# A change to a kernel

A Trainium2 kernel in Tile for eight cores. Each change is traced through the code before it is run; then its result is given, and at the end why.

## The inputs

From the reference program:

~~~python
D_MODEL = 2048
BATCH = 1
SEQ = 256
DEPTH = 2
EPS = 1e-6
A_WIDTH = D_MODEL // 2
A_BLOCKS = 8
A_BLOCK = A_WIDTH // A_BLOCKS
A_CONV = 4
LRU_C = 8.0
B_WIDTH = D_MODEL // 2
B_HEAD = 64
B_HEADS = B_WIDTH // B_HEAD
B_DECAY_RANK = 64
B_AAA_RANK = 64
B_GATE_RANK = 160
B_PROJ = 3 * B_WIDTH + B_DECAY_RANK + B_AAA_RANK + B_GATE_RANK
B_SPLITS = (B_WIDTH, 2 * B_WIDTH, 3 * B_WIDTH, 3 * B_WIDTH + B_DECAY_RANK, 3 * B_WIDTH + B_DECAY_RANK + B_AAA_RANK)
B_LN_EPS = 64e-5
EVEN_IN = 2 * A_WIDTH + B_PROJ
C_WIDTH = 2 * D_MODEL
C_HEADS = 8
C_HEAD = C_WIDTH // C_HEADS
C_QKV_BLOCK = 4
C_CONV = 4
C_CHUNK = 64
D_FF = 5632
FFN_CONV = 3
N_EVEN = (DEPTH + 1) // 2
N_ODD = DEPTH // 2
kernel_name = 'hybrid_rglru_rwkv7_mlstm_convffn'
~~~

The reference program's inputs, by name, type and shape, before any split over the cores:

~~~text
x: bfloat16 [1, 256, 2048]
even_norm: bfloat16 [1, 2048]
even_w_in: bfloat16 [1, 2048, 5408]
a_conv_w: bfloat16 [1, 4, 1024]
a_conv_b: bfloat16 [1, 1024]
a_w_r: bfloat16 [1, 8, 128, 128]
a_b_r: bfloat16 [1, 1024]
a_w_i: bfloat16 [1, 8, 128, 128]
a_b_i: bfloat16 [1, 1024]
a_lambda: bfloat16 [1, 1024]
b_mu: bfloat16 [1, 3360]
b_w0: bfloat16 [1, 1024]
b_w_up: bfloat16 [1, 64, 1024]
b_a0: bfloat16 [1, 1024]
b_a_up: bfloat16 [1, 64, 1024]
b_g_up: bfloat16 [1, 160, 1024]
b_k_k: bfloat16 [1, 1024]
b_k_a: bfloat16 [1, 1024]
b_r_k: bfloat16 [1, 16, 64]
b_ln_w: bfloat16 [1, 1024]
b_ln_b: bfloat16 [1, 1024]
even_w_out: bfloat16 [1, 2048, 2048]
odd_norm: bfloat16 [1, 2048]
odd_w_in: bfloat16 [1, 2048, 8192]
c_conv_w: bfloat16 [1, 4, 4096]
c_conv_b: bfloat16 [1, 4096]
c_w_q: bfloat16 [1, 1024, 4, 4]
c_w_k: bfloat16 [1, 1024, 4, 4]
c_w_v: bfloat16 [1, 1024, 4, 4]
c_w_if: bfloat16 [1, 3, 4096, 16]
c_b_if: bfloat16 [1, 16]
c_ln_w: bfloat16 [1, 4096]
c_skip: bfloat16 [1, 4096]
odd_w_out: bfloat16 [1, 4096, 2048]
ffn_norm: bfloat16 [2, 2048]
ffn_w_gate: bfloat16 [2, 2048, 5632]
ffn_w_up: bfloat16 [2, 2048, 5632]
ffn_conv_w: bfloat16 [2, 3, 5632]
ffn_conv_b: bfloat16 [2, 5632]
ffn_w_down: bfloat16 [2, 5632, 2048]
final_norm: bfloat16 [2048]
~~~

## The kernel

This version passes the check below. Parts that the changes do not touch are left out, as marked.

~~~python
from contextlib import ExitStack
import concourse.bass as bass
from concourse import mybir
from concourse.masks import make_identity
BF = mybir.dt.bfloat16
F32 = mybir.dt.float32
A = mybir.AluOpType
AF = mybir.ActivationFunctionType
ALL = ("core_a", "core_b", "hbm")
G8 = [list(range(8))]
DECAY = 0.6065306597126334
def input_shard_spec():
# ... lines 13 to 26 left out
class K:
    def __init__(self, tc, ins, outs):
        self.tc, self.nc, self.ins, self.out = tc, tc.nc, ins, outs[0]
# ... lines 30 to 39 left out
    def constants(self, P):
# ... lines 41 to 43 left out
        nc.gpsimd.affine_select(out=self.sel4[:], in_=self.sel4[:], pattern=[[-4, 32]], compare_op=A.is_ge, fill=0.0,
                                base=0, channel_multiplier=1)
        nc.gpsimd.affine_select(out=self.sel4[:], in_=self.sel4[:], pattern=[[4, 32]], compare_op=A.is_ge, fill=0.0,
# ... lines 47 to 65 left out
    def masks(self, P, behind):
# ... lines 67 to 69 left out
        i_ = nc.gpsimd.affine_select(out=self.tri[:], in_=self.tri[:], pattern=[[1, 128]],
                                compare_op=A.is_ge, fill=0.0, base=0, channel_multiplier=-1)
# ... lines 72 to 74 left out
        i_ = nc.gpsimd.affine_select(out=self.cmask[:], in_=self.cmask[:], pattern=[[1, 128]],
                                compare_op=A.is_ge, fill=-1e30, base=0, channel_multiplier=-1)
        self.after(i_, behind)
    def e_masks(self, E, behind):
        nc = self.nc
        V, Q = nc.vector, nc.gpsimd
# ... lines 81 to 86 left out
        for i in range(3):
            i_ = Q.affine_select(out=self.m3[:, i, :], in_=self.m3[:, i, :], pattern=[[1, 128]],
                                 compare_op=A.is_gt if i == 1 else A.is_ge, fill=0.0, base=0, channel_multiplier=-1)
# ... lines 90 to 92 left out
        i_ = Q.affine_select(out=low[:], in_=low[:], pattern=[[-1, 128]], compare_op=A.is_gt, fill=0.0, base=0,
# ... lines 94 to 97 left out
        for i, b in enumerate((2, 8, 32)):
            nb = 128 // b
            v = dg[:, i, :].rearrange("p (n b) -> p n b", n=nb)
            i_ = Q.affine_select(out=v, in_=v, pattern=[[-b, nb], [0, b]], compare_op=A.is_ge, fill=0.0, base=0,
                                 channel_multiplier=1)
            self.after(i_, behind)
            Q.affine_select(out=v, in_=v, pattern=[[b, nb], [0, b]], compare_op=A.is_ge, fill=0.0, base=b - 1,
                            channel_multiplier=-1)
        self.mT = E.tile([128, 1, 128], BF, name="mT")
        self.mL = E.tile([128, 4, 128], BF, name="mL")
        V.tensor_mul(out=self.mT[:, 0, :], in0=dg[:, 0, :], in1=self.m3[:, 1, :])
        V.tensor_copy(out=self.mL[:, 0, :], in_=dg[:, 0, :])
        for i in range(1, 4):
            V.tensor_sub(out=self.mL[:, i, :], in0=dg[:, i, :], in1=dg[:, i - 1, :])
        for i in range(4):
            V.tensor_mul(out=self.mL[:, i, :], in0=self.mL[:, i, :], in1=low[:])
    def rows_to_cols(self, P, rows, n, name):
        nc = self.nc
        ps = self.sm.tile([128, n], BF, name="pcol", tag="sm")
# ... lines 117 to 120 left out
    def load_params(self, P):
        nc, ins, pid = self.nc, self.ins, self.pidg
# ... lines 123 to 154 left out
        lora0 = self.lora0 = P.tile([128, 128], BF, name="lora0")
        nc.gpsimd.dma_start(out=lora0[0:64, :], in_=ins["b_w_up"][0])
        nc.gpsimd.dma_start(out=lora0[64:128, :], in_=ins["b_a_up"][0])
# ... lines 158 to 171 left out
        nc, ins = self.nc, self.ins
# ... lines 173 to 229 left out
    def even(self, P, E):
        nc, ins, tc = self.nc, self.ins, self.tc
        pid = self.pids
        mm, sm = self.mm, self.sm
        V, S, T, Q = nc.vector, nc.scalar, nc.tensor, nc.gpsimd
# ... lines 235 to 245 left out
        lora0 = self.lora0
# ... lines 247 to 252 left out
            for i in range(2):
                self.bulk(w4[q][:, :, 672 + i * 128:672 + (i + 1) * 128],
                          kp(w_in[0, ks, bass.ds(pid * 128 + i * 1024, 128)]))
        pw = sm.tile([128, 4, 128], F32, name="pw", tag="sm")
        self.warm(pw, 8)
        p0 = self.rows_to_cols(P, self.pr0, 17, "pc0")
        col = self.col
        dv = E.tile([128, 24], F32, name="dv")
        D = lambda i: dv[:, i:i + 1]
        lrp = E.tile([128, 64], F32, name="lrp")
        V.memset(lrp[:], 0.0)
        xw, ss = self.xw, E.tile([128, 1], F32, name="ss")
        junk = bf("junk", (128, 512))
        S.activation(out=junk[:], in_=xw[:], func=AF.Square, accum_out=ss[:])
        pt = sm.tile([128, 4, 128], BF, name="pt", tag="sm")
        for j in range(4):
            T.transpose(pt[:, j, :], xw[:, j * 128:(j + 1) * 128], self.idb[:])
        pss = sm.tile([128, 32], F32, name="pss", tag="sm")
        T.matmul(pss[:], ss[:].to_broadcast([128, 128]), self.sel4[:], start=True, stop=True)
        pw = sm.tile([128, 4, 128], F32, name="pw2", tag="sm")
        self.warm(pw, 4)
        rbo = E.tile([128, 32], F32, name="rbo")
        S.activation(out=rbo[:], in_=pss[:], func=AF.Ln, scale=1.0 / 2048, bias=self.rmseps[:, 0:1])
        rbi = S.activation(out=rbo[:], in_=rbo[:], func=AF.Exp, scale=-0.5)
        hg = E.tile([128, 16, 32], F32, name="hg")
        V.tensor_mul(out=hg[:].rearrange("p (s j) t -> p j s t", s=4),
                     in0=pt[:].rearrange("p j (t s) -> p j s t", s=4),
                     in1=p0[:, 0:16].rearrange("p (s j) -> p j s", s=4).unsqueeze(3).to_broadcast([128, 4, 4, 32]))
        hTo = bf("hTo", (128, 512))
        hTi = V.tensor_mul(out=hTo[:].rearrange("p (k t) -> p k t", k=16), in0=hg[:],
                     in1=rbo[:].unsqueeze(1).to_broadcast([128, 16, 32]))
        hT = self.W.tile([128, 8, 512], BF, name="hT", tag="oo1")
        self.gather(hT[:], hTo[:], "s0")
        lr0 = E.tile([128, 32], F32, name="lr0")
        pl0 = sm.tile([128, 32], F32, name="pl0", tag="sm")
        for kt in range(16):
            T.matmul(pl0[:], w4[kt // 4][:, kt % 4, 0:128], hTo[:, kt * 32:kt * 32 + 32], start=(kt == 0),
                     stop=(kt == 15))
        V.tensor_copy(out=lr0[:], in_=pl0[:])
        lrg0 = E.tile([128, 8, 32], F32, name="lrg0")
        self.gather(lrg0[:], lr0[:], "s1")
        plr = sm.tile([128, 2, 32], F32, name="plr", tag="sm")
        for b, n in enumerate((128, 32)):
            for kt in range(16):
                T.matmul(plr[0:n, b, :], w4[kt // 4][:, kt % 4, 128 + b * 128:128 + b * 128 + n],
                         hTo[:, kt * 32:kt * 32 + 32], start=(kt == 0 and b == 0), stop=(kt == 15),
                         skip_group_check=True)
        V.tensor_copy(out=lrp[:, 0:32], in_=plr[:, 0, :])
        rsp = V.tensor_copy(out=lrp[0:32, 32:64], in_=plr[0:32, 1, :])
        lrg = E.tile([128, 8, 64], F32, name="lrg")
        self.gather(lrg[:], lrp[:], "s0")
        self.e_masks(E, rsp)
        pc = self.rows_to_cols(P, self.pr1, self.pn1, "pc1")
        m0 = col["mur"]
        V.tensor_scalar(out=dv[:, 0:6], in0=pc[:, m0:m0 + 6], scalar1=-1.0, scalar2=1.0, op0=A.mult, op1=A.add)
        c1 = lambda k: pc[:, col[k]:col[k] + 1]
        for i, k in ((8, "b_w0"), (9, "b_a0"), (10, "b_k_a")):
            V.tensor_scalar_mul(D(i), c1(k), 0.5)
        V.tensor_scalar(out=D(11), in0=D(10), scalar1=-1.0, scalar2=1.0, op0=A.mult, op1=A.add)
        pw = sm.tile([128, 4, 128], F32, name="pw3", tag="sm")
        self.warm(pw, 4)
        lam = p0[:, 16:17]
        self.after(S.activation(out=D(12), in_=lam, func=AF.Abs), rbi)
        S.activation(out=D(13), in_=D(12), func=AF.Exp, scale=-1.0)
        S.activation(out=D(14), in_=D(13), func=AF.Ln, bias=1.0)
        S.activation(out=D(19), in_=D(14), func=AF.Tanh)
        V.tensor_scalar(out=D(15), in0=lam, scalar1=-1.0, scalar2=0.0, op0=A.mult, op1=A.max)
        V.tensor_add(out=D(16), in0=D(15), in1=D(14))
        V.tensor_scalar_mul(D(17), D(16), -4.0)
        V.tensor_scalar_mul(D(18), D(16), 4.0)
        self.masks(P, rsp)
        self.load_params2(P, E)
        self.load_wout()
        self.load_weights_a(P)
        V.memset(self.dn5[64:128, :], 0.0)
        def project(p, c0, k0=0, k1=16, behind=None):
            for kt in range(k0, k1):
                i_ = T.matmul(p.rearrange("p (r t) -> p r t", r=8), w4[kt // 4][:, kt % 4, c0:c0 + 128],
                              hT[:, :, kt * 32:kt * 32 + 32], start=(kt == 0), stop=(kt == 15))
                if behind is not None:
# ... lines 333 to 340 stand in the diff
            dst = t[0:n].rearrange("p (r t) -> p r t", r=8)
            i_ = S.activation(out=dst, in_=src, func=AF.Copy, scale=dv[0:n, mi:mi + 1])
            if behind is not None:
                self.after(i_, behind)
            mu = pc[0:n, m0 + mi:m0 + mi + 1]
            j_ = V.scalar_tensor_tensor(out=dst[:, :, 1:32], in0=src[:, :, 0:31], scalar=mu, in1=dst[:, :, 1:32],
                                        op0=A.mult, op1=A.add)
            if behind2 is not None:
                self.after(j_, behind2)
            j_ = V.scalar_tensor_tensor(out=dst[:, 1:8, 0], in0=src[:, 0:7, 31], scalar=mu, in1=dst[:, 1:8, 0],
                                        op0=A.mult, op1=A.add)
            if behind2 is not None:
                self.after(j_, behind2)
            return t
        def mix(name, ps, mi, n=128, behind=None, behind2=None):
            t = f32("mx_" + name)
            i_ = S.activation(out=t[0:n], in_=ps, func=AF.Copy, scale=dv[0:n, mi:mi + 1])
            if behind is not None:
                self.after(i_, behind)
            j_ = V.scalar_tensor_tensor(out=t[0:n, 1:256], in0=ps[:, 0:255], scalar=pc[0:n, m0 + mi:m0 + mi + 1],
                                        in1=t[0:n, 1:256], op0=A.mult, op1=A.add)
            if behind2 is not None:
                self.after(j_, behind2)
            return t
        v2 = lambda t: t[:].rearrange("p (c t) -> p c t", c=2)
        l0 = mixl("l0", 0, 3)
        lo0 = bf("lo0")
        S.activation(out=lo0[0:64], in_=l0[0:64], func=AF.Tanh)
        V.tensor_copy(out=lo0[64:128], in_=l0[64:128])
        zps = sm.tile([128, 256], F32, name="zps", tag="sm")
# ... lines 371 to 377 stand in the diff
        thw = f32("thw")
        S.activation(out=thw[:], in_=zps[:], func=AF.Tanh, scale=0.5, bias=D(8))
        tha = f32("tha")
        thai = S.activation(out=tha[:], in_=aps[:], func=AF.Tanh, scale=0.5, bias=D(9))
        lw = f32("lw")
        V.tensor_scalar(out=lw[:], in0=thw[:], scalar1=-0.5 * DECAY, scalar2=-0.5 * DECAY, op0=A.mult, op1=A.add)
        L = f32("L", (128, 257))
        V.memset(L[:, 0:1], 0.0)
        scan = V.tensor_tensor_scan(out=L[:, 1:257], data0=self.onesf[:, 0:1].to_broadcast([128, 256]), data1=lw[:],
                             initial=0.0, op0=A.mult, op1=A.add)
        nlm = f32("nlm", (128, 2))
        V.tensor_scalar_mul(nlm[:], L[:, 64:257:128], -1.0)
# ... lines 390 to 397 stand in the diff
        kne = f32("kne", (128, 2, 128), "lw2t")
        i_ = V.tensor_copy(out=kne[:].rearrange("p c (h k) -> p (c h) k", h=2),
                           in_=knt[:].rearrange("p c h -> p (c h)").unsqueeze(2).to_broadcast([128, 4, 64]))
        self.after(i_, scan)
        kn = sm.tile([128, 2, 128], F32, name="kn", tag="sm")
# ... lines 403 to 409 stand in the diff
        self.after(i_, knp)
        kfi = Q.tensor_mul(out=kf[:], in0=kf[:], in1=k[:])
        def pdma(out, in_):
            self.after(nc.gpsimd.dma_start(out=out, in_=in_), kfi)
        self.load_params_rest(kfi)
        gup0, gup1 = bf("gup0", (128, 128)), bf("gup1", (32, 128))
        wri = bf("wri", (128, 2, 128))
        pdma(wri[:, 0, :], ins["a_w_r"][0, 0])
        pdma(wri[:, 1, :], ins["a_w_i"][0, 0])
        pdma(gup0[:], ins["b_g_up"][0, 0:128, :])
        pdma(gup1[:], ins["b_g_up"][0, 128:160, :])
        self.yg = self.W.tile([128, 2, 8, 256], BF, name="yg", tag="oo0")
        xo = self.xo = P.tile([128, 2, 256], BF, name="xo")
        pdma(xo[:], x[0, :, bass.ds(self.pidg * 256, 256)].rearrange("(c p) f -> p c f", p=128))
        Ep = f32("Ep", (128, 2, 129))
        Em = f32("Em", (128, 2, 128))
        for c in range(2):
            S.activation(out=Ep[:, c, :], in_=L[:, c * 128:c * 128 + 129], func=AF.Exp, bias=nlm[:, c:c + 1])
            S.activation(out=Em[:, c, :], in_=L[:, c * 128 + 1:c * 128 + 129], func=AF.Exp, scale=-1.0,
                         bias=L[:, c * 128 + 64:c * 128 + 65])
        gm = f32("gm", (128, 1))
        gmi = S.activation(out=gm[:], in_=L[:, 192:193], func=AF.Exp, bias=nlm[:, 0:1])
        kk = f32("kk")
        V.scalar_tensor_tensor(out=kk[:], in0=k[:], scalar=c1("b_k_k"), in1=kn[:].rearrange("p c t -> p (c t)"),
                               op0=A.mult, op1=A.mult)
        AR = bf("AR", (128, 2, 2, 128))
        ari = V.scalar_tensor_tensor(out=AR[:, :, 0, :], in0=v2(kk), scalar=-1.0, in1=Ep[:, :, 0:128], op0=A.mult,
                               op1=A.mult)
        bt, kt_ = bf("bt", (128, 2, 128)), bf("ktl", (128, 2, 128))
        tb = f32("tb", (128, 256), "rbe")
        V.scalar_tensor_tensor(out=tb[:], in0=tha[:], scalar=1.0, in1=kk[:], op0=A.add, op1=A.mult)
        bti = V.scalar_tensor_tensor(out=bt[:], in0=v2(tb), scalar=0.5, in1=Em[:], op0=A.mult, op1=A.mult)
        V.tensor_mul(out=AR[:, :, 1, :], in0=v2(r), in1=Ep[:, :, 1:129])
        kti = V.tensor_mul(out=kt_[:], in0=v2(kf), in1=Em[:])
        self.after(kti, bti)
        l1 = mixl("l1", 1, 4, behind=gmi, behind2=kti)
        hs = [slice(0, 64), slice(64, 128)]
        graw = bf("graw", (128, 2, 2, 4, 128))
        glt = bf("glt", (128, 2, 2, 128))
        pg = {}
        for h in range(2):
            ps = sm.tile([128, 2, 128], F32, name="gramt", tag="sm")
            for c in range(2):
                T.matmul(ps[:, c, :], AR[hs[h], c, 0, :], bt[hs[h], c, :], start=True, stop=True)
            (S.copy if h == 0 else V.tensor_copy)(out=glt[:, h], in_=ps[:])
        for c in range(2):
            for h in range(2):
                ps = sm.tile([128, 2, 128], F32, name="gram", tag="sm")
                i_ = T.matmul(ps[:], bt[hs[h], c, :], AR[hs[h], c, :, :], start=True, stop=True)
                if h == 0:
# ... lines 460 to 466 stand in the diff
        loT = [bf(f"loT{c}", (128, 2, 3, 128)) for c in range(2)]
        lo = [bf(f"lo{c}", (128, 2, 3, 128)) for c in range(2)]
        def mbc(m, l):
            return m[:, l, :].unsqueeze(1).to_broadcast([128, 2, 128])
        for c in range(2):
            X = E.tile([128, 2, 128], BF, name=f"X{c}", bufs=2)
            XT = E.tile([128, 2, 128], BF, name=f"XT{c}", bufs=2)
            if c == 1:
                self.after(V.tensor_copy(out=graw[:, 1, 1, 0:2], in_=g11[:]), xti)
# ... lines 476 to 482 stand in the diff
        vb = bf("vb")
        for l in (1, 2):
            for c in range(2):
                Q.tensor_mul(out=lo[c][:, :, l, :], in0=glt[:, :, c, :], in1=mbc(self.mL, l + 1))
        pA = mm.tile([128, 2, 256], F32, name="pA", tag="pa", bufs=1)
        fills = [(pA[:, i, :], kt, 672 + i * 128, kt == 0 and i == 0) for kt in range(16) for i in range(2)]
        def fill(behind, n):
            for p, kt, c0, st in fills[0:n]:
                i_ = T.matmul(p.rearrange("p (r t) -> p r t", r=8), w4[kt // 4][:, kt % 4, c0:c0 + 128],
# ... lines 492 to 497 stand in the diff
            pT, pTT, Ts, TTs, S2s, Zs = [], [], [], [], [], []
            for c in range(2):
                a = sm.tile([128, 2, 128], F32, name="slT", tag="sm")
                b = sm.tile([128, 2, 128], F32, name="slTT", tag="sm")
                for h in range(2):
                    T.matmul(a[:, h, :], XTs[c][:, h, :], lo[c][:, h, l, :], start=True, stop=True)
                for h in range(2):
                    pe = T.matmul(b[:, h, :], lo[c][:, h, l, :], XTs[c][:, h, :], start=True, stop=True)
                Tc, TT = bf(f"T{c}", (128, 2, 128)), bf(f"TT{c}", (128, 2, 128))
                V.tensor_copy(out=Tc[:], in_=a[:])
                S.copy(out=TT[:], in_=b[:])
# ... lines 509 to 515 stand in the diff
                T.matmul(pri[:, 1, :], wri[:, 1, :], xcb[:], start=True, stop=True)
                thr, thi = f32("thr", (128, 256), "mx_l0"), f32("thi", (128, 256), "mx_l1")
                i_ = S.activation(out=thr[:], in_=pri[:, 0, :], func=AF.Tanh, scale=0.5, bias=D(6))
                self.after(i_, last)
                S.activation(out=thi[:], in_=pri[:, 1, :], func=AF.Tanh, scale=0.5, bias=D(7))
            for c in range(2):
                a = mm.tile([128, 2, 128], F32, name="slS", tag="pa" if c == 1 and l > 1 else "mm",
                            bufs=1 if c == 1 and l > 1 else 3)
                b = mm.tile([128, 2, 128], F32, name="slZ", tag="mm")
                T.matmul(b[:], self.idb[:], Xs[c][:], start=True, stop=False, skip_group_check=True)
                for h in range(2):
                    T.matmul(b[:, h, :], TTs[c][:, h, :], Xs[c][:, h, :], start=False, stop=True,
                             skip_group_check=True)
                T.matmul(a[:], self.idb[:], idb2, start=True, stop=False, skip_group_check=True)
                for h in range(2):
                    pe = T.matmul(a[:, h, :], Ts[c][:, h, :], TTs[c][:, h, :], start=False, stop=True,
                                  skip_group_check=True)
                S2, Z = bf(f"S2{c}", (128, 2, 128)), bf(f"Z{c}", (128, 2, 128))
                zi = S.copy(out=Z[:], in_=b[:])
                V.tensor_copy(out=S2[:], in_=a[:])
# ... lines 536 to 542 stand in the diff
                aa = f32("aa", (128, 256), "mx_l2")
                aai = S.activation(out=aa[:], in_=thr[:], func=AF.Exp, scale=D(17), bias=D(17))
                self.after(aai, zi)
                i_ = S.activation(out=g1[:], in_=g1[:], func=AF.Tanh, scale=0.7978845608028654)
                self.after(i_, aai)
                a2 = f32("a2", (128, 256), "rbe")
                V.tensor_mul(out=a2[:], in0=aa[:], in1=aa[:])
                V.scalar_tensor_tensor(out=a2[:], in0=a2[:], scalar=1.0, in1=tq[:], op0=A.add, op1=A.mult)
                V.tensor_scalar_max(a2[:], a2[:], 1e-19)
                ix = f32("ix", (128, 256), "lw2t")
                V.scalar_tensor_tensor(out=ix[:], in0=thi[:], scalar=1.0, in1=xc[:], op0=A.add, op1=A.mult)
                sqb = i_
                Q.tensor_scalar(out=g1[:], in0=g1[:], scalar1=1.0, scalar2=None, op0=A.add)
                Q.tensor_mul(out=g1[:], in0=g1[:], in1=ga[:])
            for c in range(2):
                XT = E.tile([128, 2, 128], BF, name=f"XT{c}", bufs=2)
                b = sm.tile([128, 2, 128], F32, name="slXT", tag="sm")
                for h in range(2):
                    T.matmul(b[:, h, :], Zs[c][:, h, :], S2s[c][:, h, :], start=True, stop=True)
                V.tensor_copy(out=XT[:], in_=b[:])
                if l < 2:
                    X = E.tile([128, 2, 128], BF, name=f"X{c}", bufs=2)
                    a = sm.tile([128, 2, 128], F32, name="slX", tag="sm")
                    for h in range(2):
                        pe = T.matmul(a[:, h, :], S2s[c][:, h, :], Zs[c][:, h, :], start=True, stop=True)
                    last = S.copy(out=X[:], in_=a[:])
# ... lines 569 to 585 stand in the diff
                for (sg, l, n) in ((sg0, l1, 128), (sg1, l2, 32)):
                    S.activation(out=l[0:n], in_=l[0:n], func=AF.Tanh, scale=0.5)
                    Q.tensor_scalar(out=sg[0:n], in0=l[0:n], scalar1=0.5, scalar2=0.5, op0=A.mult, op1=A.add)
                Gs = []
                for c in range(2):
                    g = bf(f"G{c}", (128, 2, 3, 128))
                    Q.tensor_mul(out=g[:, :, 1, :], in0=graw[:, c, :, 2, :], in1=mbc(self.m3, 1))
                    Q.tensor_mul(out=g[:, :, 0, :], in0=graw[:, c, :, 1, :], in1=mbc(self.m3, 0))
                    Q.tensor_mul(out=g[:, :, 2, :], in0=graw[:, c, :, 3, :], in1=mbc(self.m3, 2))
                    Gs.append(g)
                for j in range(4):
                    i_ = Q.tensor_scalar(out=adiag[:, j, :], in0=self.idb[:], scalar1=C("aconv", j), scalar2=None,
                                         op0=A.mult)
                    self.after(i_, vbi)
                rk0, rk = f32("rk0", (128, 256), "mx_k"), bf("rk")
                Q.tensor_mul(out=rk0[:], in0=r[:], in1=kf[:])
                Q.tensor_scalar(out=rk[:], in0=rk0[:], scalar1=C("b_r_k"), scalar2=None, op0=A.mult)
            if l == 1:
                S.copy(out=xb[:, 3:259], in_=pA[:, 0, :])
                ga = f32("ga")
                V.tensor_copy(out=ga[:], in_=pA[:, 1, :])
                pcv = mm.tile([128, 256], F32, name="pcv", tag="mm")
                for j in range(4):
                    T.matmul(pcv[:], adiag[:, j, :], xb[:, j:j + 256], start=(j == 0), stop=(j == 3))
                xcb, xc = bf("xcb"), f32("xc")
                S.activation(out=xcb[:], in_=pcv[:], func=AF.Identity, bias=C("a_conv_b"))
                S.activation(out=xc[:], in_=pcv[:], func=AF.Identity, bias=C("a_conv_b"))
                g1 = f32("g1", (128, 256), "lw")
                Q.tensor_mul(out=g1[:], in0=ga[:], in1=ga[:])
                Q.tensor_scalar(out=g1[:], in0=g1[:], scalar1=0.044715, scalar2=1.0, op0=A.mult, op1=A.add)
                Q.tensor_mul(out=g1[:], in0=g1[:], in1=ga[:])
                ps = sm.tile([128, 2, 128], BF, name="ptb", tag="sm")
                T.transpose(ps[:, 0, :], bt[:, 0, :], self.idb[:])
                T.transpose(ps[:, 1, :], kt_[:, 0, :], self.idb[:])
                BK = bf("BK", (128, 2, 128))
                S.copy(out=BK[:], in_=ps[:])
                ps = sm.tile([128, 128], BF, name="pat", tag="sm")
                T.transpose(ps[:], AR[:, 1, 0, :], self.idb[:])
                At = bf("At", (128, 128))
                S.copy(out=At[:], in_=ps[:])
                ps = sm.tile([128, 2, 128], BF, name="ptv", tag="sm")
                for c in range(2):
                    T.transpose(ps[:, c, :], vb[:, c * 128:(c + 1) * 128], self.idb[:])
                Vt = bf("Vt", (128, 2, 128))
                V.tensor_copy(out=Vt[:], in_=ps[:])
                Rv = bf("Rv", (128, 2, 2, 64))
                for c in range(2):
                    ps = mm.tile([128, 2, 64], F32, name="rps", tag="mm")
                    for h in range(2):
                        T.matmul(ps[:, h, :], Gs[c][:, h, 1, :], Vt[:, c, hs[h]], start=True, stop=True)
                    (S.copy if c == 0 else V.tensor_copy)(out=Rv[:, c], in_=ps[:])
        gps = sm.tile([128, 256], F32, name="gps", tag="sm")
        T.matmul(gps[:], gup0[:], sg0[:], start=True, stop=False)
        T.matmul(gps[:], gup1[:], sg1[0:32, :], start=False, stop=True)
        bps = sm.tile([128, 256], F32, name="bps", tag="sm")
        T.matmul(bps[:], self.blk[:], rk[:], start=True, stop=True)
        bon = f32("bon", (128, 256), "thw")
        bi = V.tensor_mul(out=bon[:], in0=bps[:], in1=v[:])
        SA = bf("SA", (128, 128))
        V.memset(SA[:], 0.0)
        U0 = bf("U0", (128, 2, 64))
        ps = sm.tile([128, 2, 64], F32, name="ups", tag="sm")
        for h in range(2):
            T.matmul(ps[:, h, :], XTs[0][:, h, :], Rv[:, 0, h, :], start=True, stop=True)
        u0i = V.tensor_copy(out=U0[:], in_=ps[:])
        self.after(u0i, bi)
        zu = sm.tile([128, 2, 2, 64], F32, name="zups", tag="sm")
        for h in range(2):
            T.matmul(zu[:, 0, h, :], XTs[1][:, h, :], At[:, hs[h]], start=True, stop=True)
            T.matmul(zu[:, 1, h, :], XTs[1][:, h, :], Rv[:, 1, h, :], start=True, stop=True)
        ZU = bf("ZU", (128, 2, 2, 64))
        zui = S.copy(out=ZU[:], in_=zu[:])
        self.after(zui, sqb)
        sq = S.activation(out=a2[:], in_=a2[:], func=AF.Sqrt)
        self.after(sq, zui)
        gT = f32("gT")
        self.after(S.copy(out=gT[:], in_=gps[:]), sq)
        sps = sm.tile([128, 64], F32, name="sps", tag="sm")
        for h in range(2):
            T.matmul(sps[hs[h], :], BK[:, 1, hs[h]], Vt[:, 0, hs[h]], start=True, stop=False)
            T.matmul(sps[hs[h], :], BK[:, 0, hs[h]], U0[:, h, :], start=False, stop=True)
        for h in range(2):
            V.tensor_scalar_mul(SA[hs[h], hs[h]], sps[hs[h], :], gm[hs[h], 0:1])
        yps0 = mm.tile([128, 2, 64], F32, name="yps0", tag="mm")
        for h in range(2):
            T.matmul(yps0[:, h, :], Gs[0][:, h, 2, :], Vt[:, 0, hs[h]], start=True, stop=False)
            T.matmul(yps0[:, h, :], Gs[0][:, h, 0, :], U0[:, h, :], start=False, stop=True)
        qps = sm.tile([128, 128], F32, name="qps", tag="sm")
        for h in range(2):
            T.matmul(qps[hs[h], :], ZU[:, 0, h, :], Gs[1][:, h, 0, :], start=True, stop=True)
        QT = bf("QT", (128, 128))
        qti = V.tensor_add(out=QT[:], in0=qps[:], in1=AR[:, 1, 1, :])
        i_ = V.scalar_tensor_tensor(out=ix[:], in0=ix[:], scalar=0.5, in1=a2[:], op0=A.mult, op1=A.mult)
        self.after(i_, u0i)
        hh = f32("hh", (128, 256), "xb2")
        i_ = V.tensor_tensor_scan(out=hh[:], data0=aa[:], data1=ix[:], initial=0.0, op0=A.mult, op1=A.add)
        self.after(i_, qti)
        paya = P.tile([128, 256], BF, name="ypaya")
        V.scalar_tensor_tensor(out=paya[:], in0=hh[:], scalar=0.5, in1=g1[:], op0=A.mult, op1=A.mult)
        self.gather(self.yg[:, 0], paya[:], "s0")
        yps1 = mm.tile([128, 2, 64], F32, name="yps1", tag="mm")
        for h in range(2):
            T.matmul(yps1[:, h, :], Gs[1][:, h, 2, :], Vt[:, 1, hs[h]], start=(h == 0), stop=False,
# ... lines 689 to 692 left out
        for i_ in self.warm(pw, 7):
# ... lines 694 to 701 left out
        S.activation(out=rr[:], in_=mv[:, :, :, 1], func=AF.Sqrt, bias=self.lneps[:, 0:1])
        V.reciprocal(out=rr[:], in_=rr[:])
        nb = E.tile([128, 2], F32, name="nb")
        V.scalar_tensor_tensor(out=nb[:], in0=mv[:, 1, :, 0], scalar=-1.0, in1=rr[:, 1, :], op0=A.mult, op1=A.mult)
# ... lines 706 to 728 left out
        ins = self.ins
# ... lines 730 to 734 left out
        ins = self.ins
# ... lines 736 to 766 left out
        ins, pid = self.ins, self.pids
# ... lines 768 to 784 left out
    def residual(self, h, ps, gcol, name):
        nc = self.nc
        V, S, T = nc.vector, nc.scalar, nc.tensor
        x = self.xres[:, :, h * 128:(h + 1) * 128]
        V.tensor_add(out=x, in0=ps, in1=x)
        sq = self.O.tile([128, 2, 128], BF, name=f"sq{h}", tag=f"sq{h}")
        S.activation(out=sq[:], in_=x, func=AF.Square)
# ... lines 792 to 795 left out
        def send():
# ... lines 797 to 799 left out
            S.copy(out=pay[:, 128:129], in_=p[:])
# ... lines 801 to 804 left out
    def rstd(self, h, e):
        nc = self.nc
        r = self.O.tile([128, 1], F32, name=f"rstd{h}")
        self.last = nc.vector.tensor_reduce(out=r[:], in_=e[:, :, 128], op=A.add, axis=mybir.AxisListType.X)
# ... lines 809 to 811 left out
    def rstd_row(self, h, r):
        nc = self.nc
        ps = self.sm.tile([128, 128], F32, name="prb", tag="sm")
        nc.tensor.matmul(ps[:], r[:, 0:1].to_broadcast([128, 128]), self.idf[:], start=True, stop=True)
        rb = self.O.tile([128, 128], F32, name=f"rb{h}")
        nc.scalar.copy(out=rb[:], in_=ps[:])
# ... lines 818 to 820 left out
    def own(self):
        P, T, S = self.P, self.nc.tensor, self.nc.scalar
# ... lines 823 to 827 left out
        S.copy(out=self.xres[:], in_=pt[:])
        self.pc2 = self.rows_to_cols(P, self.pr2, self.pn2, "pc2")
    def even_out(self):
        T = self.nc.tensor
        pw = self.mm.tile([128, 4, 128], F32, name="pw6", tag="mm")
        self.warm(pw, 2)
        self.own()
        pw = self.mm.tile([128, 4, 128], F32, name="pw5", tag="mm")
        self.warm(pw, 2)
        ps = self.mm.tile([128, 2, 256], F32, name="peo", tag="mm")
# ... lines 838 to 842 left out
        def part(h, ct):
            hs = slice(h * 128, (h + 1) * 128)
            for kt in range(8):
                T.matmul(ps[:, ct, hs], self.wout[:, 8 + kt, ct * 128:(ct + 1) * 128], self.yg[:, 1, kt, hs],
# ... lines 847 to 853 left out
    def ffn_up(self, h, part, idle=0):
        nc, O = self.nc, self.O
        V, S, T, Q = nc.vector, nc.scalar, nc.tensor, nc.gpsimd
# ... lines 857 to 859 left out
        ps = self.mm.tile([128, 4, 128], F32, name=f"pg{part}", tag="mm")
# ... lines 861 to 905 left out
    def ffn_down(self, h, q):
# ... lines 907 to 911 left out
        ps = self.mm.tile([128, 4, 128], F32, name="pd", tag="mm")
# ... lines 913 to 918 left out
        if q % 2 == 0:
            nc.scalar.copy(out=dst, in_=src)
# ... lines 921 to 926 left out
        er, T = self.fs[h]["er"], self.nc.tensor
        ps = self.sm.tile([128, 2, 128], F32, name="pred", tag="sm")
# ... lines 929 to 931 left out
    def mlstm_setup(self, P):
        nc, ins = self.nc, self.ins
        V, S, T, Q = nc.vector, nc.scalar, nc.tensor, nc.gpsimd
# ... lines 935 to 939 left out
        B(Q.affine_select(out=mk[:], in_=mk[:], pattern=[[-4, 32]], compare_op=A.is_ge, fill=0.0, base=0,
                        channel_multiplier=1))
        B(Q.affine_select(out=mk[:], in_=mk[:], pattern=[[4, 32]], compare_op=A.is_ge, fill=0.0, base=3,
# ... lines 943 to 955 left out
        for i in range(3):
# ... lines 957 to 959 left out
            S.copy(out=bdt[:, i], in_=ps[:])
# ... lines 961 to 988 left out
        V = self.nc.vector
# ... lines 990 to 999 left out
    def ml_x(self, h, e):
        nc, O = self.nc, self.O
        V, T, Q = nc.vector, nc.tensor, nc.gpsimd
        f = self.fs[h] = dict(e=e)
        r = self.rstd(h, e)
        px = self.mm.tile([128, 4, 128], F32, name="pxm", tag="mm")
# ... lines 1006 to 1017 left out
        V.tensor_tensor(out=xm[:, :, 3:131], in0=px[:], in1=f["rb4"], op=A.mult)
    def ml_z(self, h, part):
        nc, O, f = self.nc, self.O, self.fs[h]
        V, S, T = nc.vector, nc.scalar, nc.tensor
        if part == 0:
            f["pz"] = self.mm.tile([128, 4, 128], F32, name="pz", tag="mm")
# ... lines 1024 to 1029 left out
        V, S, Q = nc.vector, nc.scalar, nc.gpsimd
        zb = f["zb"] = O.tile([128, 4, 128], F32, name=f"zb{h}", tag=f"cv{h}")
        i_ = V.tensor_tensor(out=zb[:], in0=f["pz"][:], in1=f["rb4"], op=A.mult)
# ... lines 1033 to 1036 left out
        V.scalar_tensor_tensor(out=zb[:], in0=th[:], scalar=1.0, in1=zb[:], op0=A.add, op1=A.mult)
    def ml_conv(self, h):
        nc, O, f = self.nc, self.O, self.fs[h]
        V, S, T = nc.vector, nc.scalar, nc.tensor
        xm = f["xm"]
        c = self.mm.tile([128, 4, 128], F32, name="pcv", tag="mm")
# ... lines 1043 to 1048 left out
        S.activation(out=th[:], in_=c[:], func=AF.Tanh)
# ... lines 1050 to 1053 left out
        V, S, T = nc.vector, nc.scalar, nc.tensor
# ... lines 1055 to 1065 left out
    def ml_qkv(self, h):
        nc, O, f = self.nc, self.O, self.fs[h]
        V, S, T, Q = nc.vector, nc.scalar, nc.tensor, nc.gpsimd
        xm, xc, mm = f["xm"], f["xc"], self.mm
        pq = mm.tile([128, 4, 128], F32, name="pq", tag="mm")
        pk = mm.tile([128, 4, 128], F32, name="pk", tag="mm")
# ... lines 1072 to 1077 left out
        S.copy(out=qT[:], in_=pq[:])
        f["kTi"] = S.copy(out=kT[:], in_=pk[:])
        pv = mm.tile([128, 4, 128], F32, name="pv", tag="mm")
# ... lines 1081 to 1083 left out
        S.copy(out=Vt[:], in_=pv[:].rearrange("p a b -> p (a b)"))
    def after(self, a, b):
        self.tc.add_manual_dep(a.ins, b.ins.name,
                               mybir.DependencyInfo(mybir.DependencyClass.NoSync, mybir.DependencyReason.DATA),
                               reason="issue order")
    def ml_a(self, h):
        nc, O, f = self.nc, self.O, self.fs[h]
        V, S, T, Q = nc.vector, nc.scalar, nc.tensor, nc.gpsimd
# ... lines 1092 to 1095 left out
        i_ = V.tensor_reduce(out=gc[:], in_=ge[:].rearrange("p r f -> p f r"), op=A.add, axis=mybir.AxisListType.X)
        t = f["t"] = O.tile([128, 8], F32, name=f"gt{h}")
        V.scalar_tensor_tensor(out=t[:, 0:1], in0=gc[:, 1:2], scalar=-1.0, in1=gc[:, 1:2], op0=A.mult, op1=A.min)
        i_ = S.activation(out=t[:, 1:2], in_=t[:, 0:1], func=AF.Exp)
# ... lines 1100 to 1110 left out
        V.tensor_copy(out=bc[:, 0:1], in_=pb[:])
        V.tensor_sub(out=bc[:, 1:2], in0=gc[:, 0:1], in1=bc[:, 0:1])
# ... lines 1113 to 1119 left out
    def ml_a2(self, h):
        nc, O, f = self.nc, self.O, self.fs[h]
        V, S, T, Q = nc.vector, nc.scalar, nc.tensor, nc.gpsimd
        ac, t, bc, Ps = f["ac"], f["t"], f["bc"], f["psc"]
        pr = self.mm.tile([128, 128], F32, name="prow", tag="mm")
        T.matmul(pr[:], ac.to_broadcast([128, 128]), self.idf[:], start=True, stop=True)
        m = f["m"] = O.tile([128, 128], F32, name=f"mrow{h}")
        V.tensor_tensor_scan(out=m[:], data0=self.zerof[:], data1=pr[:],
                             initial=(0.0 if h == 0 else self.fs[0]["m"][:, 127:128]), op0=A.add, op1=A.max)
        rt = O.tile([128, 128], F32, name=f"rt{h}")
        V.scalar_tensor_tensor(out=rt[:], in0=m[:], scalar=-1.0, in1=self.cmask[:], op0=A.mult, op1=A.add)
# ... lines 1131 to 1142 left out
        V.scalar_tensor_tensor(out=junk[:], in0=m[:], scalar=1.0, in1=self.idf[:], op0=A.mult, op1=A.mult,
                               accum_out=t[:, 4:5])
        V.tensor_add(out=t[:, 5:6], in0=t[:, 4:5], in1=bc[:, 0:1])
        S.activation(out=t[:, 6:7], in_=t[:, 5:6], func=AF.Exp, scale=-1.0)
    def ml_b(self, h):
        nc, O, f = self.nc, self.O, self.fs[h]
        V, S, T, Q = nc.vector, nc.scalar, nc.tensor, nc.gpsimd
# ... lines 1150 to 1153 left out
        pn = self.mm.tile([128, 512], F32, name="pnum", tag="mm")
# ... lines 1155 to 1157 left out
        V.tensor_copy(out=d[:, 6:7], in_=pd[:])
        V.scalar_tensor_tensor(out=d[:, 0:1], in0=d[:, 6:7], scalar=-1.0, in1=d[:, 6:7], op0=A.mult, op1=A.max)
        V.tensor_max(out=d[:, 0:1], in0=d[:, 0:1], in1=t[:, 6:7])
        i_ = V.scalar_tensor_tensor(out=d[:, 1:2], in0=d[:, 0:1], scalar=4e-6, in1=d[:, 0:1], op0=A.mult, op1=A.mult)
        st = O.tile([128, 6], F32, name=f"mst{h}")
        self.after(V.bn_stats(out=st[:], in_=pn[:]), i_)
        V.bn_aggr(out=d[:, 2:4], in_=st[:])
        i_ = V.scalar_tensor_tensor(out=d[:, 4:5], in0=d[:, 3:4], scalar=4.0, in1=d[:, 1:2], op0=A.mult, op1=A.add)
# ... lines 1166 to 1168 left out
        O, f, V = self.O, self.fs[h], self.nc.vector
        d, pn, i_ = f["d"], f["pn"], f["d4"]
# ... lines 1171 to 1175 left out
        i_ = V.tensor_scalar(out=dd[:, 0, :], in0=self.idf[:], scalar1=d[:, 5:6], scalar2=None, op0=A.mult)
        if h == 1:
            self.after(i_, f["hni"])
        V.scalar_tensor_tensor(out=dd[:, 1, :], in0=self.idf[:], scalar=d[:, 5:6], in1=dd[:, 0, :], op0=A.mult,
                               op1=A.subtract)
    def ml_c(self, h):
        nc, O, f = self.nc, self.O, self.fs[h]
        V, T = nc.vector, nc.tensor
# ... lines 1184 to 1192 left out
        V.tensor_mul(out=pay[:].rearrange("p (a b) -> p a b", a=4), in0=pt[:], in1=f["zb"][:])
        f["eh"] = O.tile([128, 8, 512], BF, name=f"hg{h}", tag=f"ex{h}")
        self.gather(f["eh"][:], pay[:], f"s{h}")
    def ml_out(self, h, ct):
        f, T = self.fs[h], self.nc.tensor
        if ct == 0:
            f["po"] = self.mm.tile([128, 2, 128], F32, name="pmo", tag="mm")
# ... lines 1200 to 1204 left out
        V, S, T = nc.vector, nc.scalar, nc.tensor
        ps = self.sm.tile([128, 256], F32, name="pfin", tag="sm")
# ... lines 1207 to 1216 left out
        S.activation(out=junk[:], in_=ps[:], func=AF.Square, accum_out=pay[:, 128:129])
        V.tensor_mul(out=pay[:].bitcast(BF)[:, 0:256], in0=ps[:], in1=self.fing[:])
# ... lines 1219 to 1223 left out
        V, S, T = nc.vector, nc.scalar, nc.tensor
# ... lines 1225 to 1235 left out
    def run(self):
# ... lines 1237 to 1239 left out
        with ExitStack() as ctx:
# ... lines 1241 to 1244 left out
            with ExitStack() as ec:
                self.mm = ec.enter_context(tc.psum_pool(name="mm", bufs=3))
                self.sm = ec.enter_context(tc.psum_pool(name="sm", bufs=4))
                E = ec.enter_context(tc.sbuf_pool(name="even", bufs=1))
# ... lines 1249 to 1252 left out
            self.mm = ctx.enter_context(tc.psum_pool(name="mm2", bufs=5, reuse_waits="tile"))
# ... lines 1254 to 1315 left out
    def ffn(self, l, x0, second, gcol, P=None):
# ... lines 1317 to 1346 left out
~~~

## The check

Each version is built for the chip and then run in the instruction-level simulator with its race detector on. The run must end, and the outputs must be finite and agree with the reference within bounds. A version can fail by a data race, a semaphore race, a deadlock, NaN or inf, wrong values, a read of memory that it has not written, or a refusal by the build. The simulator fills memory that was never written with NaN and refuses most reads of bytes that still belong to an earlier tile. Tile gives a tile its slot at its first write; tiles of one tag take their slots in the order in which the code first writes them, while other ready work may be reordered; a deadlock over slots is found when the kernel is built.

## Change 1, to the kernel above

~~~diff
--- before.py
+++ after.py
@@ -333,8 +333,7 @@
                     self.after(i_, behind)
             return i_
         pK, pR, pV = [mm.tile([128, 256], F32, name=f"p{n_}", tag="mm") for n_ in "KRV"]
-        project(pK[:], 416)
-        prj = project(pR[:], 288, 0, 8)
+        prj = project(pK[:], 416)
         def mixl(name, b, mi, n=128, behind=None, behind2=None):
             t = f32("mx_" + name)
             src = lrg0[0:n] if b == 0 else lrg[0:n, :, (b - 1) * 32:b * 32]
@@ -371,7 +370,8 @@
         i_ = T.matmul(zps[:], lora0[0:64, :], lo0[0:64, :], start=True, stop=True)
         self.after(i_, prj)
         aps = sm.tile([128, 256], F32, name="aps", tag="sm")
-        T.matmul(aps[:], lora0[64:128, :], lo0[64:128, :], start=True, stop=True)
+        i_ = T.matmul(aps[:], lora0[64:128, :], lo0[64:128, :], start=True, stop=True)
+        prj = project(pR[:], 288, 0, 8, i_)
         k = mix("k", pK[:], 1)
         kx2 = bf("kx2")
         S.activation(out=kx2[:], in_=k[:], func=AF.Square, scale=c1("b_k_k"))
@@ -390,8 +390,8 @@
         kps = sm.tile([128, 2, 2], F32, name="kps", tag="sm")
         for c in range(2):
             i_ = T.matmul(kps[:, c, :], kx2[:, c * 128:(c + 1) * 128], self.blk[:, 0:128:64], start=True, stop=True)
-        project(pR[:], 288, 8, 16, i_)
-        prj = project(pV[:], 544, 0, 8, i_)
+            self.after(i_, prj)
+        prj = project(pR[:], 288, 8, 16, i_)
         knt = f32("knt", (128, 2, 2))
         V.tensor_scalar_max(knt[:], kps[:], 1e-12)
         knp = Q.tensor_tensor(out=knt[:], in0=knt[:], in1=self.mhalf4[:], op=A.pow)
@@ -403,7 +403,7 @@
         for c in range(2):
             i_ = T.matmul(kn[:, c, :], kne[:, c, :], self.idf[:], start=True, stop=True)
             self.after(i_, prj)
-        project(pV[:], 544, 8, 16, i_)
+        project(pV[:], 544, 0, 16, i_)
         r = mix("r", pR[:], 0, behind=thai)
         kf = f32("kf")
         i_ = Q.tensor_scalar(out=kf[:], in0=tha[:], scalar1=D(10), scalar2=D(11), op0=A.mult, op1=A.add)
@@ -460,7 +460,14 @@
                     S.copy(out=graw[:, c, h, 0:2], in_=ps[:])
                 elif c == 0:
                     V.tensor_copy(out=graw[:, c, h, 0:2], in_=ps[:])
-                g11 = ps
+                g11, gri = ps, i_
+        for c in range(2):
+            ps = mm.tile([128, 2, 2, 128], F32, name="gramk", tag="mm")
+            for h in range(2):
+                i_ = T.matmul(ps[:, h], kt_[hs[h], c, :], AR[hs[h], c, :, :], start=True, stop=True)
+                self.after(i_, gri)
+            S.copy(out=graw[:, c, :, 2:4, :], in_=ps[:])
+        gri = i_
         adiag = bf("adiag", (128, 4, 128))
         XTs, Xs = [None, None], [None, None]
         idb2 = self.idb[:].unsqueeze(1).to_broadcast([128, 2, 128])
@@ -476,7 +483,7 @@
             V.tensor_mul(out=XT[:], in0=graw[:, c, :, 0, :], in1=mbc(self.mT, 0))
             xti = V.tensor_add(out=XT[:], in0=XT[:], in1=idb2)
             V.tensor_mul(out=lo[c][:, :, 0, :], in0=glt[:, :, c, :], in1=mbc(self.mL, 1))
-            V.tensor_mul(out=X[:], in0=glt[:, :, c, :], in1=mbc(self.mL, 0))
+            self.after(V.tensor_mul(out=X[:], in0=glt[:, :, c, :], in1=mbc(self.mL, 0)), xti)
             xi = V.tensor_add(out=X[:], in0=X[:], in1=idb2)
             Xs[c], XTs[c] = X, XT
         v = mix("v", pV[:], 2, behind=gmi, behind2=xi)
@@ -492,6 +499,7 @@
                               hT[:, :, kt * 32:kt * 32 + 32], start=st, stop=(kt == 15), skip_group_check=True)
                 self.after(i_, behind)
             del fills[0:n]
+        fill(gri, 8)
         xb = bf("xb", (128, 259))
         V.memset(xb[:, 0:3], 0.0)
         for l in range(3):
@@ -509,7 +517,7 @@
                 Ts.append(Tc)
                 TTs.append(TT)
             if l < 2:
-                fill(pe, 4)
+                fill(pe, 5)
             else:
                 pri = mm.tile([128, 2, 256], F32, name="pri", tag="mm")
                 T.matmul(pri[:, 0, :], wri[:, 0, :], xcb[:], start=True, stop=True)
@@ -536,7 +544,7 @@
                 S2s.append(S2)
                 Zs.append(Z)
             if l < 2:
-                fill(pe, 6)
+                fill(pe, 5)
             else:
                 tq = f32("tq", (128, 256), "tha")
                 self.after(S.activation(out=tq[:], in_=thr[:], func=AF.Tanh, scale=D(18), bias=D(18)), zi)
@@ -569,17 +577,12 @@
                     Xs[c] = X
                 XTs[c] = XT
             if l < 2:
-                fill(pe, 6)
+                fill(pe, 2)
             if l == 0:
                 pc3 = self.pc3 = self.rows_to_cols(P, self.pr3, self.pn3, "pc3")
                 C = lambda k, i=0: pc3[:, col[k] + i:col[k] + i + 1]
                 for i, k_ in ((6, "a_b_r"), (7, "a_b_i")):
                     V.tensor_scalar_mul(D(i), C(k_), 0.5)
-                for c in range(2):
-                    for h in range(2):
-                        ps = mm.tile([128, 2, 128], F32, name="gramk", tag="mm")
-                        T.matmul(ps[:], kt_[hs[h], c, :], AR[hs[h], c, :, :], start=True, stop=True)
-                        gki = S.copy(out=graw[:, c, h, 2:4], in_=ps[:])
                 vbi = Q.tensor_copy(out=vb[:], in_=v[:])
                 l2 = mixl("l2", 2, 5, 32, behind=last)
                 sg0, sg1 = bf("sg0"), bf("sg1")
~~~

### Trace

1. The diff, hunk by hunk.
   - Projections: `pK` is projected in full and `pR` 0..8 moves away; `prj` becomes the last `pK` matmul. PSUM tag "mm".
   - `aps` gets a handle; `pR` k-tiles 0..8 are issued behind it.
   - The `kps` matmuls go after `prj`; `pR` 8..16 follows them, and `prj` is rebound to it.
   - `pV` 0..16 goes behind the last `kn` matmul.
   - `gri` is recorded; two `gramk` tiles [128, 2, 2, 128] fp32, tag "mm", are written and copied into `graw[:, c, :, 2:4, :]`.
   - An `after` on the `X` multiply, with `xti`.
   - `fill(gri, 8)` is added; fill counts change 4→5, 6→5, 6→2; the four old `gramk` tiles are removed from l == 0.

2. Does each projection still sum 16 k-tiles once? `pK` runs kt 0..15, start at 0, stop at 15. `pR` runs 0..7 behind `aps`, then 8..15 behind the last `kps`, with start only at kt == 0 in the first call. `pV` runs 0..15 in one call. The accumulating groups of `pK`, `pR` and `pV` sit in different "mm" slots, and the small matmuls between `pR`'s halves write "sm" tiles, so no `start` clears a live group's bits. The sums hold.

3. Can the new ordering edges form a cycle? The forced PE order is `pK`, `zps`, `aps`, `pR` 0..7, `kps`, `pR` 8..15, `kn`, `pV`.
   - `zps` and `aps` need `lo0`, which comes from `l0 = mixl("l0", 0, 3)` and the gathered `lrg0`, not from `pR`.
   - `kps` needs `kx2`, from `mix("k", pK[:], 1)`, which needs only `pK`.
   - `kn` needs `kne`, held after `scan`, which needs `lw`, `thw` and `zps`.
   - `r = mix("r", pR[:], 0, behind=thai)` needs `aps`.

   Every edge points backwards in that list, so no cycle appears.

4. Do the "mm" slots (bufs=3) come free in first-write order? `pK`, `pR` and `pV` fill the three. `gramk` c=0 takes the first one released, after `mix("k")`; c=1 the next, after `mix("r")`. Both mixes precede the inputs of `gramk` in data: `kf` is multiplied by `k`, and `AR[:, :, 1, :]` reads `r`.

   The next first write is `slZ` of l=0, c=0. It may need `pV`'s slot, released by `v = mix("v", pV[:], 2, behind=gmi, behind2=xi)`, or a `gramk` slot, released by `S.copy(out=graw[:, c, :, 2:4, :], in_=ps[:])`. `xi` depends on `glt`, `graw` and the masks, none of which needs `slZ`. No deadlock follows.

5. Do the fills still cover all of `pA`? `fills` holds 16 × 2 = 32 entries. The new counts are 8 before the loop, then 5 + 5 + 2 = 12 at l = 0 and 12 at l = 1: 8 + 12 + 12 = 32. The old ones were 4 + 6 + 6 = 16, twice. `S.copy(out=xb[:, 3:259], in_=pA[:, 0, :])` sits at l == 1 after the third fill, so every k-tile is in. `pA` has the only "pa" slot, and the first printed reuse is `slS` at l = 2, c = 1, after the reads of `pA`. The start flag is given once, on kt == 0 and i == 0; column half i = 1 finds its bits cleared by it and overwrites. This is correct.

6. Are the `gramk` shapes and size legal? Per partition 2 × 2 × 128 × 4 = 2048 bytes, exactly one bank. `ps[:, h]` is [128, 2, 128], so N = 256; `kt_[hs[h], c, :]` is [64, 128] and `AR[hs[h], c, :, :]` is [64, 2, 128]. The copy's output is [128, 2, 2, 128], like its input. Later reads such as `graw[:, c, :, 2, :]` on Q get the same (c, h, index) layout as before, and every byte is written.

7. Does the second `start=True` in that bank harm the first half? At h = 1 it clears the bits of the whole bank in the written quadrants, but not data. The h = 0 result in columns 0..255 needs no further accumulation, so its value survives that. The flags alone are harmless.

8. Which part of the array does each matmul use? `hs = [slice(0, 64), slice(64, 128)]`. For h = 0 the operands start at partition 0 with K = 64; for h = 1 they start at partition 64 with K = 64. The Trainium skill's TensorE page takes the row tile from the operands' start partition, so these are row tiles 0..63 and 64..127, in different row groups, and matmuls on different row groups run concurrently, starting a few ns apart.

   Where do they write? Both write output partitions 0..127, all four quadrants, of the same `ps` bank: columns 0..255 and 256..511. Is there an order between them? `self.after(i_, gri)` ties each to the last `gram` matmul, not to each other; it is a NoSync edge on one engine. Both are TensorE matmuls into the same tile, so they have queue order only. Their inputs `kt_` and `AR` are the same tiles, so both are ready together, and in code order they are adjacent.

   The Trainium skill's PSUM page says different row tiles may not access one bank at the same time, that software must synchronise them, and that two TensorE writes of this kind raise a collision at four or more fp32 columns. Disjoint columns do not help, and here 256 columns are written. Nothing printed closes this: the first semaphore after the pair is the one for `S.copy`.

9. Do other tiles show this layout? The removed code allocated `gramk` inside the h loop, one bank per row tile. `gram` does the same per (c, h). `gramt` shares a bank over c, with h fixed, so one row tile. `zps` and `aps`, with rows 0..63 and 64..127, are separate tiles. `sps` and `qps` split output partitions with K = 128, which are column tiles. `gps` mixes K = 128 with K = 32 from row 0, which share rows. The new `gramk` is the only printed pair of disjoint row tiles in one bank.

10. Remaining places. `self.after(V.tensor_mul(... mbc(self.mL, 0)), xti)` names the `xti` of the same trip, set two lines above, on the same engine. `g11` is still the c = 1, h = 1 `gram` tile in "sm", and its copy waits on the c = 0 `xti`. `gki` is no longer defined; no printed line reads it, and the left-out lines cannot be checked. SBUF use does not grow.

11. Weighing. The schedule, slots, fill counts and layout of the change hold. The fault is the merged `gramk` bank: for each c, two adjacent matmuls from row tiles 0 and 64 write the same bank and quadrants with only queue order between them. It occurs on both trips, and the forecast is that the race detector reports a PSUM conflict there. The remaining doubt is whether the detector covers two writes of the same engine.

Verdict before the run: it fails with a data race (chance of passing: 22 in 100).

### Result

The version failed with a data race.

~~~text
concourse.bass_interp.WorkerRaceCondition: Worker process crashed during simulation: 1 (exit code 1), 2 (exit code 1), 3 (exit code 1), 4 (exit code 1), 5 (exit code 1), 6 (exit code 1), 7 (exit code 1), 8 (exit code 1)
Worker 1 raised bass_rust.PsumBankConflict: PSUM bank conflict (core 0): PE WRITE(gramk_572) and the earlier PE WRITE(gramk_572) both use PSUM bank 0, partitions 0-31, and nothing orders them: the earlier instruction is PE instruction #265 and engine PE is only synchronized with PE instructions through #255. PSUM collision: two Tensor Engine matmuls from different row tiles (stationary operands at SBUF partitions 0 and 64, tiling mode 64x128) write the same PSUM bank quadrant (partitions 0-127 and 0-127) without ordering. The PE array runs different row tiles of one tiling mode concurrently; o [cut]
Prior Instruction I-573 :  PE Matmult out=[dt.float32@gramk_572_set:[[512, 128], [1, 256]]] in=[dt.bfloat16@AR_538_set:[[512, 64], [1, 256]], dt.bfloat16@ktl_541_set:[[256, 64], [1, 128]]] start_tensor_calc=True stop_tensor_calc=True tile_size=(64, 128) tile_position=(0, 0) ldweights=False  layer=timed_kernel
Current Instruction I-574 :  PE Matmult out=[dt.float32@gramk_572_set+256:[[512, 128], [1, 256]]] in=[dt.bfloat16@AR_538_set+32768:[[512, 64], [1, 256]], dt.bfloat16@ktl_541_set+16384:[[256, 64], [1, 128]]] start_tensor_calc=True stop_tensor_calc=True tile_size=(64, 128) tile_position=(64, 0) ldweights=False  update:S[PE_88]+=2 layer=timed_kernel
Prior Instruction Traceback:
File "kernel.py", line 1349, in kernel
K(tc, ins, outs).run()
File "kernel.py", line 1254, in run
self.even(P, E)
File "kernel.py", line 467, in even
i_ = T.matmul(ps[:, h], kt_[hs[h], c, :], AR[hs[h], c, :, :], start=True, stop=True)
Current
~~~

## Trying a fix

Step 8 found it: I-573 (row tile 0) and I-574 (row tile 64) write `gramk_572`, bank 0; PE #265 is unordered, with waits only through #255. One repair is one row tile per bank: fixing `h` per tile keeps two banks and two copies. No other printed tile repeats it.

~~~diff
--- before.py
+++ after.py
@@ -462,10 +462,10 @@
                     V.tensor_copy(out=graw[:, c, h, 0:2], in_=ps[:])
                 g11, gri = ps, i_
-        for c in range(2):
+        for h in range(2):
             ps = mm.tile([128, 2, 2, 128], F32, name="gramk", tag="mm")
-            for h in range(2):
-                i_ = T.matmul(ps[:, h], kt_[hs[h], c, :], AR[hs[h], c, :, :], start=True, stop=True)
+            for c in range(2):
+                i_ = T.matmul(ps[:, c], kt_[hs[h], c, :], AR[hs[h], c, :, :], start=True, stop=True)
                 self.after(i_, gri)
-            S.copy(out=graw[:, c, :, 2:4, :], in_=ps[:])
+            S.copy(out=graw[:, :, h, 2:4, :], in_=ps[:])
         gri = i_
         adiag = bf("adiag", (128, 4, 128))
~~~

Each `gramk` bank now receives both matmuls from one row tile, as `gramt` does, and the two row tiles write separate live slots. The second `start=True` clears bits, not the finished columns. Tile count, slot order and fill counts stay the same. The copy now strides over `c` in `graw`, with matching shape [128, 2, 2, 128]. The remaining risk is a fault in the moved projections or fills that the first error hid; it looks small. Chance of passing: 88 in 100.

The patched version passed the check.

The run confirms that with one `h` per `gramk` bank the check no longer reports a conflict, and that edges, slots and fills pass in the simulator; the patched version was not run on a chip. The patch cures the fault and adds no ordering edge. It keeps two tiles and two copies, but `graw[:, c, :, 2:4, :]` for one `c` is now complete only after both copies. No hunk was tested alone.

## Why change 1 failed

The rule that decides the case is on the Trainium skill's PSUM page: matmuls from different row tiles of one tiling mode may not write one bank and quadrant without ordering, and disjoint columns do not help. Before the change, `gramk` was allocated inside the `h` loop, so each matmul had a bank of its own. A chip would be harmed: the page measured error 1004 at four or more fp32 columns, and here there are 256 per matmul.

The trace in hindsight. The forecast was right, and step 8 decided it. The doubt in step 11, whether the detector covers two writes of one engine, is settled: it reports PE against PE. That the second trip also collides was not shown, since the check stopped at the first `gramk` tile. Steps 3, 4 and 5, on edges, slots and the 8 + 12 + 12 = 32 fills, fit the pass of the patched version, which differs only in the `gramk` loop. The same pass settles step 10's open point about `gki` for the simulated run.

To carry over. When matmuls that had a PSUM tile each are merged into one bank, check where each one's stationary operand starts in SBUF: those at partitions 0 and 64, with 64 rows each as here, are one example of different row tiles. Where their outputs share a 32-partition quadrant, different row tiles of one tiling mode need separate banks, or a wait or an explicit drain between them, even at disjoint columns; a NoSync edge such as `self.after` gives only issue order.
